# A change to a kernel

A Trainium2 kernel in Tile. Each change is traced through the code before it is run; then its result is given, and at the end why.

## The inputs

From the reference program:

~~~python
D_MODEL = 1024
BATCH = 1
SEQ = 512
DEPTH = 2
D_MIX = D_MODEL
D_POOL = D_MIX // 2
D_SGU = D_MIX // 2
POOL_WINDOWS = (2, 4, 8, 16)
N_POOL_GROUPS = len(POOL_WINDOWS)
POOL_GROUP_DIM = D_POOL // N_POOL_GROUPS
CHUNK = 128
SGU_HEADS = 4
SGU_HEAD_DIM = D_SGU // SGU_HEADS
D_IN = D_POOL + 2 * D_SGU
D_FF = 2816
CONV_WIDTH = 3
N_MOD = 6
DEEPNORM_ALPHA = (2.0 * DEPTH) ** 0.25
DEEPNORM_BETA = (8.0 * DEPTH) ** -0.25
LN_EPS = 1e-5
kernel_name = "hybrid_pool_sgu_convffn_deepnorm_adaln"
_first_inputs = setup_inputs
_narrow_inputs = setup_inputs
~~~

The reference program's inputs, by name, type and shape:

~~~text
x: float32 [1, 512, 1024]
c: float32 [1, 1024]
ada_w: float32 [2, 1024, 6144]
ada_b: float32 [2, 6144]
w_in: float32 [2, 1024, 1536]
pool_w: float32 [2, 4, 128, 128]
pool_scale: float32 [2, 512]
sgu_ln_g: float32 [2, 512]
sgu_ln_b: float32 [2, 512]
sgu_w: float32 [2, 4, 128, 128]
sgu_b: float32 [2, 4, 128]
w_out: float32 [2, 1024, 1024]
ln1_g: float32 [2, 1024]
ln1_b: float32 [2, 1024]
w_up: float32 [2, 1024, 5632]
conv_w: float32 [2, 3, 2816]
conv_b: float32 [2, 2816]
w_down: float32 [2, 2816, 1024]
ln2_g: float32 [2, 1024]
ln2_b: float32 [2, 1024]
~~~

## The kernel

This version passes the check below.

~~~python
from contextlib import ExitStack
import concourse.bass as bass
import concourse.tile as tile
from concourse import mybir
from concourse.masks import make_identity
from concourse._compat import with_exitstack
F32 = mybir.dt.float32
F32R = mybir.dt.float32r
AF = mybir.ActivationFunctionType
ALU = mybir.AluOpType
PSUM = bass.MemoryType.PSUM
P = 128
L = 2
D = 1024
S = 512
KD = D // P
NCH = S // P
DFF = 2816
NFF = DFF // P
HALF = 512
WINDOWS = (2, 4, 8, 16)
ALPHA = (2.0 * L) ** 0.25
EPS = 1e-5
FIRST = ((8, 0), (1,), (9, 2), (3,), (10,), (4,), (11,), (5,))
N_UNITS, N_RAW, N_ADA, N_SPLIT = 29, 4, 3, 6
AHEAD, N_IDLE = 2, (3, 16)
LENT = 12
MIX_FILL, OUT_FILL = (8, 4, 3, 1, 1, 1), (1, 2, 2, 1)
STAGES = ((0, 12), (12, 22))
C_ADAB, C_G1, C_B1, C_G2, C_B2 = 0, 48, 56, 64, 72
C_CW, C_CB, C_PS = 80, 80 + 3 * NFF, 80 + 4 * NFF
N_COLS = C_PS + 4
@with_exitstack
def trunk(ctx: ExitStack, tc: tile.TileContext, a: dict, out: bass.AP):
    nc = tc.nc
    V, G, A, T = nc.vector, nc.gpsimd, nc.scalar, nc.tensor
    const = ctx.enter_context(tc.tile_pool(name="const", bufs=1))
    units = ctx.enter_context(tc.tile_pool(name="units", bufs=N_UNITS))
    wraw = ctx.enter_context(tc.tile_pool(name="wraw", bufs=N_RAW))
    wsplit = ctx.enter_context(tc.tile_pool(name="wsplit", bufs=N_SPLIT))
    hpool = ctx.enter_context(tc.tile_pool(name="hpool", bufs=4))
    rows = ctx.enter_context(tc.tile_pool(name="rows", bufs=2))
    small = ctx.enter_context(tc.tile_pool(name="small", bufs=4))
    psum = ctx.enter_context(tc.tile_pool(name="psum", bufs=8, space=PSUM))
    ctx.enter_context(tc.manual_schedule())
    def unit(name, dt=F32):
        return units.tile([P, HALF], dt, tag="unit", name=name)
    def bank(name):
        return psum.tile([P, HALF], F32, tag="bank", name=name)
    def halves(hf):
        return slice(hf * HALF, (hf + 1) * HALF)
    def load(src, name, f=slice(0, 1024)):
        raw = wraw.tile([P, 1024], F32, tag="raw", name=f"raw_{name}")
        nc.sync.dma_start(raw[:, f], src[:, f])
        return raw
    araw = [const.tile([P, D], F32, name=f"ada{i}") for i in range(N_ADA)]
    xr = [const.tile([P, D], F32, name=f"xr{c}") for c in range(NCH)]
    lent = xr + [rows.tile([P, D], F32, tag="nrow", name=f"lent{i}") for i in range(2)]
    ada_free = araw + lent
    def among(t, ts):
        return any(t is x for x in ts)
    def load_ada(at, own=False):
        raw = next(t for t in ada_free if not own or among(t, araw))
        ada_free[:] = [t for t in ada_free if t is not raw]
        nc.sync.dma_start(raw, a["ada_w"][at])
        return raw
    class Parts:
        def renew(self, name):
            self.tiles = [hpool.tile([P, 4, S], F32R, tag="h", name=f"{name}{i}") for i in range(2)]
        def __getitem__(self, at):
            _, k, t = at
            if isinstance(k, slice):
                return self.tiles[k.start // 4][:, :, t]
            return self.tiles[k // 4][:, k % 4, t]
    hh, hl = Parts(), Parts()
    hh.renew("hh_0")
    hl.renew("hl_0")
    c_in = const.tile([P, KD], F32, name="c_in")
    nc.sync.dma_start(c_in, a["c"])
    cols = [const.tile([P, N_COLS], F32, name=f"cols{l}") for l in range(L)]
    rcnt = const.tile([P, 16], F32, name="rcnt")
    ident = const.tile([P, P], F32, name="ident")
    make_identity(nc, ident)
    c_th = const.tile([P, KD], F32, name="c_th")
    A.activation(c_th, c_in, AF.Tanh, scale=0.5)
    ident_r = const.tile([P, P], F32R, name="ident_r")
    V.tensor_copy(ident_r, ident)
    ones = const.tile([P, P], F32, name="ones")
    V.memset(ones, 1.0)
    V.scalar_tensor_tensor(c_th, c_th, 1.0, c_in, op0=ALU.add, op1=ALU.mult)
    c2 = const.tile([P, D], F32, name="c2")
    def spread(to, col, second=A.copy):
        for hf in range(2):
            ps = bank("spread")
            for j in range(4):
                k = 4 * hf + j
                T.transpose(ps[:, j * P : (j + 1) * P], col[:, k : k + 1].to_broadcast([P, P]), ident)
            (second if hf else A.copy)(to[:, halves(hf)], ps)
    idle = bank("idle")
    def idle_mms(n):
        for i in range(n):
            T.matmul(idle, ident_r, ident_r.unsqueeze(1).to_broadcast([P, 4, P]), start=True, stop=True)
    idle_mms(N_IDLE[0])
    spread(c2, c_th, V.tensor_copy)
    idle_mms(N_IDLE[1])
    neg_half = const.tile([P, 1], F32, name="neg_half")
    V.memset(neg_half, -0.5)
    sgc, sbc = [const.tile([P, L, 4], F32, name=n) for n in ("sgc", "sbc")]
    modc = [const.tile([P, 48], F32, name=f"modc{l}") for l in range(L)]
    order = []
    for l in range(L):
        w_in = (0, 1, 2, 3, 8, 9, 10, 11) if l else [i for f in FIRST for i in f]
        order += [("w_in", (l, i)) for i in (*w_in, *(i for i in range(4, 8) if i not in w_in))]
        order += [("w_out", (l, hf, i)) for hf in range(2) for i in range(4)]
        for j0, j1 in STAGES:
            order += [("w_up", (l, j, gv)) for j in range(j0, j1) for gv in range(2)]
            order += [("w_down", (l, hf, i)) for hf in range(2) for i in range(j0 // 2, j1 // 2)]
    raws, ready = [], []
    count = {"load": 0, "split": 0, "live": 0, "ahead": 0}
    def wload(n=1):
        for _ in range(n):
            i = count["load"]
            if i < len(order):
                name, at = order[i]
                raws.append(load(a[name][at], f"{name}{i}", slice(0, 1024) if i else halves(0)))
                count["load"] += 1
    def wsplit_next(in_units, defer):
        i = count["split"]
        if i == count["load"]:
            wload()
        raw = raws.pop(0)
        parts = []
        for hf in range(2):
            if in_units:
                src = raw[:, halves(hf)]
                hi, lo = unit(f"whi{i}_{hf}", F32R), unit(f"wlo{i}_{hf}", F32R)
                parts.append((hi, lo, 4 * hf))
            else:
                src = raw
                hi = wsplit.tile([P, 1024], F32R, tag="whi", name=f"whi{i}")
                lo = wsplit.tile([P, 1024], F32R, tag="wlo", name=f"wlo{i}")
                parts = [(hi, lo, 0), (hi, lo, 0)]
            def split(f, lo=lo, src=src, hi=hi):
                A.copy(hi[:, f], src[:, f])
                def lower():
                    V.tensor_tensor(lo[:, f], src[:, f], hi[:, f].bitcast(F32), op=ALU.subtract)
                if defer is None:
                    lower()
                else:
                    defer.append(lower)
            if i:
                split(slice(0, src.shape[-1]))
            else:
                split(halves(0))
                defer.append(lambda: split(halves(1)))
            if not in_units:
                break
        def at(k, n=1):
            hi, lo, k0 = parts[k // 4]
            w = slice((k - k0) * P, (k - k0 + n) * P)
            return hi[:, w], lo[:, w]
        count["split"] += 1
        count["live"] += not in_units
        ready.append((at, in_units))
    def refill(n=1, defer=None, in_units=False):
        for _ in range(n):
            if count["split"] < len(order) and (in_units or count["live"] < N_SPLIT):
                wsplit_next(in_units, defer)
                while count["load"] < min(len(order), count["split"] + count["ahead"]):
                    wload()
    def get():
        assert ready, count
        return ready.pop(0)
    def free(w):
        count["live"] -= not w[1]
    def mm3(ps, w, x, start, stop):
        T.matmul(ps, w[0], x[0], start=start, stop=False)
        T.matmul(ps, w[0], x[1], start=False, stop=False)
        T.matmul(ps, w[1], x[0], start=False, stop=stop)
    def mix_loads(l):
        tiles = [unit(f"{n}{l}") for n in ("poolw", "wst", "sb")]
        nc.sync.dma_start(tiles[0], a["pool_w"][l])
        nc.sync.dma_start(tiles[1], a["sgu_w"][l])
        nc.sync.dma_start(tiles[2], a["sgu_b"][l : l + 1, :].partition_broadcast(P))
        return tiles
    def first_mix_loads():
        tiles = mix_loads(0)
        with nc.allow_non_contiguous_dma(reason="columns of the gating norm"):
            for t, n in ((sgc, "sgu_ln_g"), (sbc, "sgu_ln_b")):
                for i in range(L):
                    nc.sync.dma_start(t[:, i, :], a[n][i].rearrange("(h d) -> d h", h=4))
        nc.sync.dma_start(cols[1], a["cols"][1])
        return tiles
    ada = [(0, v) for v in (2, 4, 3, 5)] + [(1, v) for v in (1, 0, 2, 4, 3, 5)]
    ada = [(l, v, n) for l, v in ada for n in range(KD)]
    ada_raw, ada_due, gates = [], [], {}
    ada_at = {"load": 0, "step": 0}
    def ada_sum(l, v, n, raw):
        o = 8 * v + n
        V.scalar_tensor_tensor(
            raw, raw, 0.5, c2, op0=ALU.mult, op1=ALU.mult, accum_out=modc[l][:, o : o + 1]
        )
        ada_free.append(raw)
    def ada_load(keep=0, most=9):
        for _ in range(most):
            i = ada_at["load"]
            own = i >= (24 if mixed else LENT)
            if i >= len(ada) or sum(1 for t in ada_free if not own or among(t, araw)) <= keep:
                return
            ada_raw.append(load_ada(ada[i], own))
            ada_at["load"] += 1
    mixed = []
    def hand_over():
        for c in range(NCH):
            nc.sync.dma_start(xr[c], a["x"][c * P : (c + 1) * P, :])
        mixed.append(True)
        ada_free[:] = [t for t in ada_free if among(t, araw)]
        for i in range(4):
            t = hpool.tile([P, 4, S], F32, tag="h", name=f"lent_h{i}").rearrange("p a b -> p (a b)")
            ada_free.extend([t[:, :D], t[:, D:]])
    def ada_flush(now=False):
        for due in ada_due:
            due[0] += 1
        while ada_due and (now or ada_due[0][0] >= 2):
            _, l, v = ada_due.pop(0)
            gates[l, v] = rows.tile([P, D], F32, tag="gate", name=f"gate{l}_{v}")
            spread(gates[l, v], modc[l][:, 8 * v : 8 * v + 8])
    def pump(n=1, upto=None):
        for _ in range(n):
            i = ada_at["step"]
            if i >= len(ada) or (upto is not None and ada[i][:2] not in upto):
                return
            ada_load(1)
            l, v, n_ = ada[i]
            ada_sum(l, v, n_, ada_raw.pop(0))
            if n_ == KD - 1:
                o = slice(8 * v, 8 * v + 8)
                V.tensor_tensor(modc[l][:, o], modc[l][:, o], cols[l][:, C_ADAB + 8 * v : C_ADAB + 8 * v + 8], op=ALU.add)
                if v in (2, 5):
                    ada_due.append([0, l, v])
            ada_at["step"] += 1
    def weave(gens, side=()):
        gens, side = list(gens), list(side)
        while gens or side:
            gens = [g for g in gens if next(g, 0) is None]
            if side:
                side.pop(0)()
    def affine_cols(l, sub, g, b):
        o = 24 * sub
        t_, s_ = modc[l][:, o : o + 8], modc[l][:, o + 8 : o + 16]
        ca = const.tile([P, KD], F32, name=f"A{l}_{sub}")
        cb = const.tile([P, KD], F32, name=f"B{l}_{sub}")
        V.tensor_scalar(ca, s_, 1.0, None, op0=ALU.add)
        V.tensor_tensor(cb, ca, b, op=ALU.mult)
        V.tensor_tensor(cb, cb, t_, op=ALU.add)
        V.tensor_tensor(ca, ca, g, op=ALU.mult)
        return ca, cb
    def rstd_of(st, name):
        mv = small.tile([P, 2], F32, tag="mv", name=f"mv_{name}")
        V.bn_aggr(mv, st)
        rs = small.tile([P, 1], F32, tag="rs", name=f"rs_{name}")
        V.tensor_scalar(rs, mv[:, 1:2], EPS, None, op0=ALU.add)
        G.tensor_tensor(rs, rs, neg_half, op=ALU.pow)
        return mv, rs
    def affine_norm(t, mv, rs, g, b, pieces=1, after=None):
        V.scalar_tensor_tensor(t, t, mv[:, 0:1], g, op0=ALU.subtract, op1=ALU.mult)
        n = t.shape[-1] // pieces
        for f in (slice(i * n, (i + 1) * n) for i in range(pieces)):
            V.scalar_tensor_tensor(t[:, f], t[:, f], rs, b[:, f], op0=ALU.mult, op1=ALU.add)
            if after:
                after(f)
    def residual(ps, c, hf, gate, f=slice(0, HALF), scale=None):
        t = unit(f"res{c}_{hf}")
        x = xr[c][:, halves(hf)][:, f]
        V.tensor_tensor(t[:, f], ps[:, f], gate[:, halves(hf)][:, f], op=ALU.mult)
        if scale is None:
            V.tensor_tensor(x, t[:, f], x, op=ALU.add)
        else:
            V.scalar_tensor_tensor(x, x, scale, t[:, f], op0=ALU.mult, op1=ALU.add)
    def turn(c, tag):
        ps = [bank(f"tr_{tag}{c}_{hf}") for hf in range(2)]
        for k in range(KD):
            T.transpose(ps[k // 4][:, (k % 4) * P : (k % 4 + 1) * P], xr[c][:, k * P : (k + 1) * P], ident)
        return ps
    def modulate(c, ps, tag, AB):
        ca, cb = AB
        cs = slice(c * P, (c + 1) * P)
        for hf in range(2):
            ks = slice(4 * hf, 4 * hf + 4)
            tmp = unit(f"ht_{tag}{c}_{hf}")
            for j in range(4):
                k, w = 4 * hf + j, slice(j * P, (j + 1) * P)
                A.activation(tmp[:, w], ps[hf][:, w], AF.Identity, bias=cb[:, k : k + 1], scale=ca[:, k : k + 1])
            t3 = tmp.rearrange("p (j t) -> p j t", j=4)
            A.copy(hh[:, ks, cs], t3)
            V.tensor_tensor(hl[:, ks, cs], t3, hh[:, ks, cs].bitcast(F32), op=ALU.subtract)
            yield
    later = []
    def next_residuals(grow, brow):
        for c in range(NCH):
            for row, op in ((grow, ALU.mult), (brow, ALU.add)):
                later.append(lambda c=c, row=row, op=op: V.tensor_tensor(xr[c], xr[c], row, op=op))
    def one_later():
        if later:
            later.pop(0)()
    def norm_rows(l, which):
        g = rows.tile([P, D], F32, tag="nrow", name=f"g{which}{l}")
        b = rows.tile([P, D], F32, tag="nrow", name=f"b{which}{l}")
        for t, n in ((g, "g"), (b, "b")):
            nc.sync.dma_start(t, a[f"ln{which}_{n}"][l : l + 1, :].partition_broadcast(P))
        return g, b
    def scaled(ts):
        for t in ts:
            A.activation(t, t, AF.Copy, scale=ALPHA)
        return ts
    def pair_mms(ps, c, w, act, i, n, f=slice(0, HALF)):
        cs = slice(c * P, (c + 1) * P)
        for j in range(2):
            ah, al = act[i + j]
            wh, wl = (t[:, f] for t in w[0](4 * j, 4))
            T.matmul(ps[:, f], ah[:, cs], wh, start=i + j == 0, stop=False)
            T.matmul(ps[:, f], ah[:, cs], wl, start=False, stop=False)
            T.matmul(ps[:, f], al[:, cs], wh, start=False, stop=i + j == n - 1)
    def project(act, hf, name, after):
        ps = [bank(f"{name}{hf}_{c}") for c in range(NCH)]
        n = len(act)
        for i in range(0, n, 2):
            w = get()
            for c in range(NCH):
                pair_mms(ps[c], c, w, act, i, n)
            free(w)
            ada_flush()
            after(i)
        return ps
    def project_and_norm(act, ps0, gate, tag, AB, scale=None):
        n = len(act)
        ws = [get() for _ in range(n // 2)]
        wload(count["split"] + 4 - count["load"])
        sts = [small.tile([P, 2, 6], F32, tag="st2", name=f"st{tag}{c}") for c in range(NCH)]
        lows = []
        def half(ps, c, hf):
            residual(ps, c, hf, gate, scale=scale)
            V.bn_stats(sts[c][:, hf, :], xr[c][:, halves(hf)])
        def split(n):
            refill(min(n, 4 - len(ready)), lows)
            while lows:
                lows.pop(0)()
        half(ps0[0], 0, 0)
        half(ps0[1], 1, 0)
        for c in range(NCH):
            ps = bank(f"{tag}pj1_{c}")
            for i in range(0, n, 2):
                pair_mms(ps, c, ws[i // 2], act, i, n)
                if c == NCH - 1:
                    free(ws[i // 2])
            if c == NCH - 1:
                split(2)
            before = modulate(c - 1, turn(c - 1, tag), tag, AB) if c else None
            half(ps, c, 1)
            mv, rs = rstd_of(sts[c], f"{tag}{c}")
            if c + 2 < NCH:
                half(ps0[c + 2], c + 2, 0)
            elif c == NCH - 1:
                split(1)
            V.tensor_scalar(xr[c], xr[c], mv[:, 0:1], rs, op0=ALU.subtract, op1=ALU.mult)
            if before:
                weave([before])
            if c == NCH - 1:
                split(4)
    def project_and_end(act, ps0, gate, grow, brow):
        n = len(act)
        ws = [get() for _ in range(n // 2)]
        sts = {}
        def stats(c, q):
            V.bn_stats(sts[c][:, q, :], xr[c][:, q * 256 : (q + 1) * 256])
        def first_half(c):
            sts[c] = small.tile([P, 4, 6], F32, tag="st4", name=f"end{c}")
            residual(ps0[c], c, 0, gate)
        def first_stats(c):
            stats(c, 0)
            stats(c, 1)
        for c in range(NCH):
            first_half(c)
        for c in range(NCH):
            first_stats(c)
        for c in range(NCH):
            parts = TOK if c == NCH - 1 else (slice(0, HALF),)
            for f in parts:
                ps = bank(f"end{c}_{f.start}")
                for i in range(0, n, 2):
                    pair_mms(ps, c, ws[i // 2], act, i, n, f)
                residual(ps, c, 1, gate, f=f)
                for q in range(f.start // 256, f.stop // 256):
                    stats(c, 2 + q)
            mv, rs = rstd_of(sts[c], f"end{c}")
            def store(f):
                nc.sync.dma_start(out[c * P : (c + 1) * P, f], xr[c][:, f])
            affine_norm(xr[c], mv, rs, grow, brow, 2, store)
    TOK = (slice(0, 256), slice(256, S))
    def feature_mms(ps, w, ts_=slice(0, S), ks=range(KD)):
        for k in ks:
            mm3(ps[:, ts_], w[0](k), (hh[:, k, ts_], hl[:, k, ts_]), k == 0, k == KD - 1)
    def after_norm(name, tag, AB):
        tiles = []
        for i in range(4):
            if i == 2:
                last = turn(NCH - 1, tag)
            tiles.append((bank(f"{name}{i}"), get()))
            feature_mms(*tiles[i], TOK[0])
        weave([modulate(NCH - 1, last, tag, AB)])
        refill(2)
        for ps, w in tiles:
            feature_mms(ps, w, TOK[1])
            free(w)
        return [ps for ps, w in tiles]
    A0 = const.tile([P, KD], F32, name="A0_0")
    B0 = const.tile([P, KD], F32, name="B0_0")
    scale_b = const.tile([P, KD], F32, name="scale_b")
    def first_load(k):
        if k >= KD:
            ada_load(1, 4)
            return
        raw = [load_ada((0, 1, k))]
        if k == 0:
            nc.sync.dma_start(cols[0], a["cols"][0])
        raw.append(load_ada((0, 0, k)))
        x = unit(f"xT{k}")
        nc.sync.dma_start(x, a["xT"][k])
        wload(len(FIRST[k]))
        if k == 0:
            nc.sync.dma_start(raws[0][:, halves(1)], a["w_in"][0, FIRST[0][0]][:, halves(1)])
        firsts.append((x, raw))
        if k == 1:
            nc.sync.dma_start(rcnt, a["rcnt"])
    def first_h(k, x, raw):
        o = slice(k, k + 1)
        for v in range(2):
            ada_sum(0, 1 - v, k, raw[v])
            if k > 1 and v == 0:
                first_lo(k - 1)
        if k:
            for to, v, b in ((A0, 8, scale_b), (B0, 0, cols[0][:, C_ADAB : C_ADAB + 8])):
                A.activation(to[:, o], modc[0][:, v + k : v + k + 1], AF.Identity, bias=b[:, o])
        else:
            V.tensor_tensor(A0[:, o], modc[0][:, 8:9], scale_b[:, o], op=ALU.add)
            V.tensor_tensor(B0[:, o], modc[0][:, o], cols[0][:, C_ADAB : C_ADAB + 1], op=ALU.add)
        A.activation(hh[:, k, :], x, AF.Identity, bias=B0[:, o], scale=A0[:, o])
        A.activation(x, x, AF.Identity, bias=B0[:, o], scale=A0[:, o])
    def first_lo(k):
        V.tensor_tensor(hl[:, k, :], firsts[k][0], hh[:, k, :].bitcast(F32), op=ALU.subtract)
    def first_w(k, defer=None):
        for i in FIRST[k]:
            refill(1, defer, in_units=3 < i < 8)
    v_ps = [bank(f"v0_{c}") for c in range(NCH)]
    a_ps, a_w, v_w, u_w, firsts, late = [], [], [], [], [], []
    for k in range(2):
        first_load(k)
    V.tensor_scalar(scale_b, cols[0][:, C_ADAB + 8 : C_ADAB + 16], 1.0, None, op0=ALU.add)
    refill(1, late)
    first_h(0, *firsts[0])
    late.pop(0)()
    second = late.pop(0)
    refill(1, late)
    first_lo(0)
    late.pop(0)()
    second()
    for k in range(KD):
        first_load(k + 2)
        old = len(a_ps)
        for i in FIRST[k]:
            if i >= 8:
                v_w.append(get())
            elif i < 4:
                a_ps.append(bank(f"a0_{i}"))
                a_w.append(get())
            else:
                u_w.append(get())
        if k + 1 < KD:
            first_w(k + 1, late)
            first_h(k + 1, *firsts[k + 1])
            for f in late:
                f()
            late.clear()
        else:
            first_lo(k)
        for ps, w in zip(a_ps[old:], a_w[old:]):
            for i in range(k):
                mm3(ps, w[0](i), (hh[:, i, :], hl[:, i, :]), i == 0, False)
        products = []
        for ps, w in zip(a_ps, a_w):
            wh, wl = w[0](k)
            products.append((ps, wh, wl, hh[:, k, :], hl[:, k, :], False))
        wh, wl = v_w[-1][0](4 * (k % 2), 4)
        for c in range(NCH):
            cs = slice(c * P, (c + 1) * P)
            products.append((v_ps[c], wh, wl, hh[:, k, cs], hl[:, k, cs], True))
        if k == 0:
            products = products[1:] + products[:1]
        for ps, wh, wl, h, _, turned in products:
            for i, w in enumerate((wh, wl)):
                x, y = (h, w) if turned else (w, h)
                T.matmul(ps, x, y, start=k == 0 and i == 0, stop=False)
        for ps, wh, wl, _, h, turned in products:
            x, y = (h, wh) if turned else (wh, h)
            T.matmul(ps, x, y, start=False, stop=k == KD - 1)
        if k % 2:
            free(v_w[-1])
    for w in a_w:
        free(w)
    ready[:0] = u_w
    done = a_ps
    def v_mms(ps, w, k):
        wh, wl = w[0](4 * (k % 2), 4)
        for c in range(NCH):
            cs = slice(c * P, (c + 1) * P)
            T.matmul(ps[c], hh[:, k, cs], wh, start=k == 0, stop=False)
            T.matmul(ps[c], hh[:, k, cs], wl, start=False, stop=False)
            T.matmul(ps[c], hl[:, k, cs], wh, start=False, stop=k == KD - 1)
    count["ahead"] = AHEAD
    wload(2)
    for l in range(L):
        col = cols[l]
        fill = () if l else ((0, 2), (0, 4), (0, 3))
        if l:
            done = after_norm(f"in{l}_", f"n2_{l - 1}_", AB1)
            refill(3)
            poolw, wst, sb = mix_loads(l)
            next_residuals(grow2, brow2)
        at, lows = [], []
        for g in range(4):
            at.append(unit(f"at{g}"))
            A.copy(at[g], done[g])
            if l == 0 and g % 2:
                count["ahead"] = 0
                refill(1, lows)
                count["ahead"] = AHEAD
        mix, pooled = [None] * 8, []
        def pool_group(g):
            w, s = WINDOWS[g], at[g]
            if w == 2:
                n = unit(f"ws{g}")
                V.tensor_tensor(n[:, 1:], s[:, : S - 1], s[:, 1:], op=ALU.subtract)
                V.memset(n[:, :1], 0.0)
                pooled.append(n)
                return
            for i in range(g + 1):
                d = 1 << i
                n = unit(f"ws{g}_{i}")
                V.tensor_tensor(n[:, d:], s[:, d:], s[:, : S - d], op=ALU.add)
                V.tensor_copy(n[:, :d], s[:, :d])
                s = n
            V.scalar_tensor_tensor(s[:, : w - 1], s[:, : w - 1], float(w), rcnt[:, : w - 1], op0=ALU.mult, op1=ALU.mult)
            V.scalar_tensor_tensor(s, at[g], -float(w), s, op0=ALU.mult, op1=ALU.add)
            pooled.append(s)
        psc = small.tile([P, 4], F32, tag="psc", name=f"psc{l}")
        for g in range(4):
            V.tensor_scalar(psc[:, g : g + 1], col[:, C_PS + g : C_PS + g + 1], 1.0 / WINDOWS[g], None, op0=ALU.mult)
        def pool_mix(g):
            ps = bank(f"pm{g}")
            T.matmul(ps, poolw[:, g * P : (g + 1) * P], pooled[g], start=True, stop=True)
            sc = psc[:, g : g + 1]
            mix[g] = unit(f"mh{g}", F32R), unit(f"ml{g}", F32R)
            A.activation(mix[g][0], ps, AF.Copy, scale=sc)
            yield
            V.scalar_tensor_tensor(
                mix[g][1], ps, sc, mix[g][0].bitcast(F32), op0=ALU.mult, op1=ALU.subtract
            )
        vn = []
        def v_norm(c, ps):
            t = unit(f"v{c}")
            vn.append(t)
            nm, ss = [small.tile([P, 1], F32, tag=n, name=f"{n}{l}_{c}") for n in ("vnm", "vss")]
            A.activation(t, ps, AF.Gelu_apprx_tanh, accum_out=nm)
            A.activation(nm, nm, AF.Copy, scale=-1.0 / HALF)
            A.activation(ps, t, AF.Square, bias=nm, accum_out=ss)
            yield
            G.tensor_scalar(ss, ss, 1.0 / HALF, EPS, op0=ALU.mult, op1=ALU.add)
            G.tensor_tensor(ss, ss, neg_half, op=ALU.pow)
            G.tensor_tensor(nm, nm, ss, op=ALU.mult)
            yield
            A.activation(t, t, AF.Identity, bias=nm, scale=ss)
        zb = unit(f"zb{l}")
        def z_bias():
            ps = bank(f"rw{l}")
            T.matmul(ps, ones, wst, start=True, stop=True)
            yield
            for h in range(4):
                o = slice(h * P, (h + 1) * P)
                V.scalar_tensor_tensor(zb[:, o], ps[:, o], sbc[:, l, h : h + 1], sb[:, o], op0=ALU.mult, op1=ALU.add)
        z_ps = []
        def z_mix(h):
            z = unit(f"z{h}")
            V.scalar_tensor_tensor(
                z.rearrange("p (c t) -> p c t", c=NCH),
                z_ps[h].rearrange("p (c t) -> p c t", c=NCH),
                sgc[:, l, h : h + 1],
                zb[:, h * P : (h + 1) * P].unsqueeze(1).to_broadcast([P, NCH, P]),
                op0=ALU.mult,
                op1=ALU.add,
            )
            V.tensor_tensor(z, z, u[h], op=ALU.mult)
            mix[4 + h] = unit(f"mh{4 + h}", F32R), unit(f"ml{4 + h}", F32R)
            A.copy(mix[4 + h][0], z)
            yield
            V.tensor_tensor(mix[4 + h][1], z, mix[4 + h][0].bitcast(F32), op=ALU.subtract)
        def z_mms():
            for h in range(4):
                z_ps.append(bank(f"z{h}"))
                for c in range(NCH):
                    T.matmul(
                        z_ps[h][:, c * P : (c + 1) * P],
                        vn[c][:, h * P : (h + 1) * P],
                        wst[:, h * P : (h + 1) * P],
                        start=True,
                        stop=True,
                    )
        u = []
        def u_tile(i):
            w, ps = get(), bank(f"u{i}")
            feature_mms(ps, w)
            free(w)
            ada_flush()
            u.append(unit(f"u{i}"))
            return ps
        def u_gelu(i, ps):
            A.activation(u[i], ps, AF.Gelu_apprx_tanh)
        def step(gens):
            return [g for g in gens if next(g, 0) is None]
        def lower_triangles():
            w3 = wst.rearrange("p (h t) -> p h t", h=4)
            G.affine_select(
                out=w3, in_=w3, pattern=[[0, 4], [1, P]], compare_op=ALU.is_ge, fill=0.0, base=0, channel_multiplier=-1
            )
        if l:
            lower_triangles()
            v_ps = [bank(f"v{l}_{c}") for c in range(NCH)]
            for k in range(KD):
                if k % 2 == 0:
                    w = get()
                v_mms(v_ps, w, k)
                if k % 2:
                    free(w)
                    pool_group(k // 2)
                    one_later()
                    refill(1)
            weave([v_norm(c, v_ps[c]) for c in range(NCH)])
            for i in range(4):
                ps = u_tile(i)
                refill(1)
                u_gelu(i, ps)
                work = []
                if i == 0:
                    work = [z_bias()]
                if i == 2:
                    z_mms()
                    work = [z_mix(0), z_mix(1), pool_mix(0), pool_mix(1)]
                if i == 3:
                    work = [pool_mix(2), pool_mix(3), z_mix(2), z_mix(3)]
                weave(work)
                one_later()
        else:
            pump(MIX_FILL[0] - 1, fill)
            poolw, wst, sb = first_mix_loads()
            lower_triangles()
            pump(1, fill)
            pool_group(0)
            norms = step([v_norm(c, v_ps[c]) for c in range(NCH)])
            ps = u_tile(0)
            pool_group(1)
            lows.pop(0)()
            pump(MIX_FILL[1], fill)
            norms = step(norms)
            u_gelu(0, ps)
            wload()
            ps = u_tile(1)
            step(norms)
            u_gelu(1, ps)
            pool_group(2)
            lows.pop(0)()
            wload()
            ps = u_tile(2)
            zbias = z_bias()
            next(zbias)
            pms = step([pool_mix(0), pool_mix(1)])
            u_gelu(2, ps)
            pool_group(3)
            next(zbias, 0)
            refill(1)
            ps = u_tile(3)
            hand_over()
            step(pms)
            pump(MIX_FILL[2], fill)
            pms = step([pool_mix(2), pool_mix(3)])
            u_gelu(3, ps)
            refill(1, late)
            z_mms()
            pump(MIX_FILL[3], fill)
            late.pop()()
            step(pms)
            refill(1, late)
            zs = step([z_mix(0), z_mix(1)])
            late.pop()()
            pump(MIX_FILL[4], fill)
            step(zs)
            refill(1, late)
            zs = step([z_mix(2), z_mix(3)])
            late.pop()()
            pump(MIX_FILL[5], fill)
            step(zs)
        def after_out(i):
            refill(1)
            pump(OUT_FILL[i // 2] if l == 0 else 1, fill)
        ps0 = project(mix, 0, f"out{l}_", after_out)
        pump(len(ada), fill)
        ada_flush(True)
        if l == 0:
            hh.renew("hh")
            hl.renew("hl")
        AB = affine_cols(l, 1, col[:, C_G1 : C_G1 + 8], col[:, C_B1 : C_B1 + 8])
        project_and_norm(mix, ps0, gates[l, 2], f"n1_{l}_", AB, None if l else ALPHA)
        grow, brow = norm_rows(l, 1)
        more = l + 1 < L
        for s, (j0, j1) in enumerate(STAGES):
            act = []
            def pair(j, pg, pv):
                y = unit(f"y{j}")
                cw = C_CW + 3 * j
                A.activation(
                    y, pg, AF.Identity, bias=col[:, C_CB + j : C_CB + j + 1], scale=col[:, cw + 2 : cw + 3]
                )
                yield
                V.scalar_tensor_tensor(
                    y[:, 1:], pg[:, : S - 1], col[:, cw + 1 : cw + 2], y[:, 1:], op0=ALU.mult, op1=ALU.add
                )
                V.scalar_tensor_tensor(
                    y[:, 2:], pg[:, : S - 2], col[:, cw : cw + 1], y[:, 2:], op0=ALU.mult, op1=ALU.add
                )
                A.activation(y, y, AF.Gelu_apprx_tanh)
                yield
                V.tensor_tensor(y, y, pv, op=ALU.mult)
                gh, gl = unit(f"gh{j}", F32R), unit(f"gl{j}", F32R)
                A.copy(gh, y)
                yield
                V.tensor_tensor(gl, y, gh.bitcast(F32), op=ALU.subtract)
                act.append((gh, gl))
            fill = ((l, 5), (l + 1, 1), (l + 1, 0)) if s == 0 else ((l + 1, 2), (l + 1, 4), (l + 1, 3))
            side = [refill, lambda: pump(1, fill)]
            j = j0
            if s == 0:
                up = after_norm(f"up{l}_", f"n1_{l}_", AB)
                next_residuals(grow, brow)
                weave([pair(0, *up[:2]), pair(1, *up[2:])], side * 4)
                scaled((grow, brow))
                j = 2
            while j < j1:
                up = []
                for gv in range(2):
                    w = get()
                    up.append(bank(f"up{gv}"))
                    feature_mms(up[gv], w)
                    free(w)
                ada_flush()
                weave([pair(j, *up)], side * 2)
                j += 1
                one_later()
            if s == 1:
                grow2, brow2 = norm_rows(l, 2)
                if more:
                    later.append(lambda: scaled((grow2, brow2)))
            def after_down(i):
                one_later()
                refill(1)
                pump(1, fill)
            ps0 = project(act, 0, f"down{l}_{s}_", after_down)
            pump(len(ada), fill)
            ada_flush(True)
            if s == 0:
                for c in range(NCH):
                    residual(ps0[c], c, 0, gates[l, 5])
                ps1 = project(act, 1, f"down{l}_{s}_", after_down)
                for c in range(NCH):
                    residual(ps1[c], c, 1, gates[l, 5])
        AB1 = affine_cols(l + 1, 0, col[:, C_G2 : C_G2 + 8], col[:, C_B2 : C_B2 + 8]) if more else None
        if more:
            project_and_norm(act, ps0, gates[l, 5], f"n2_{l}_", AB1)
        else:
            project_and_end(act, ps0, gates[l, 5], grow2, brow2)
def _layout(i):
    import numpy as np
    f = {k: np.asarray(v) for k, v in i.items()}
    def col(v):
        return v.reshape(L, -1, P).transpose(0, 2, 1)
    cw = f["conv_w"].reshape(L, 3, NFF, P).transpose(0, 3, 2, 1).reshape(L, P, 3 * NFF)
    cols = [col(f[n]) for n in ("ada_b", "ln1_g", "ln1_b", "ln2_g", "ln2_b")]
    cols += [cw, col(f["conv_b"]), col(f["pool_scale"])]
    w_in = f["w_in"]
    w_au = w_in[:, :, :1024].reshape(L, KD, P, 8, P).transpose(0, 3, 2, 1, 4).reshape(L, 8, P, 1024)
    w_v = w_in[:, :, 1024:].reshape(L, 4, 2, P, HALF).transpose(0, 1, 3, 2, 4).reshape(L, 4, P, 1024)
    def by_half(w):
        n = w.shape[1] // (2 * P)
        return w.reshape(L, n, 2, P, 2, HALF).transpose(0, 4, 1, 3, 2, 5).reshape(L, 2, n, P, 1024)
    t = {
        "x": f["x"][0],
        "xT": f["x"][0].T.reshape(KD, P, S),
        "c": f["c"].reshape(KD, P).T,
        "cols": np.concatenate(cols, axis=2),
        "ada_w": f["ada_w"].reshape(L, D, 6, KD, P).transpose(0, 2, 3, 4, 1),
        "w_in": np.concatenate([w_au, w_v], axis=1),
        "pool_w": f["pool_w"].transpose(0, 2, 1, 3).reshape(L, P, 512),
        "sgu_w": f["sgu_w"].transpose(0, 3, 1, 2).reshape(L, P, 512),
        "sgu_b": f["sgu_b"].reshape(L, 512),
        "sgu_ln_g": f["sgu_ln_g"],
        "sgu_ln_b": f["sgu_ln_b"],
        "w_out": by_half(f["w_out"]),
        "w_up": f["w_up"].reshape(L, KD, P, 2, NFF, P).transpose(0, 4, 3, 2, 1, 5).reshape(L, NFF, 2, P, 1024),
        "w_down": by_half(f["w_down"]),
        "rcnt": np.broadcast_to(1.0 / np.arange(1, 17, dtype=np.float32), (P, 16)),
    }
    for n in ("ln1_g", "ln1_b", "ln2_g", "ln2_b"):
        t[n] = f[n]
    return {k: np.ascontiguousarray(v) for k, v in t.items()}
def kernel(**inputs):
    import concourse.bacc as _bacc
    from concourse.bass_utils import run_bass_kernel_spmd as _run
    nc = _bacc.Bacc("TRN2", target_bir_lowering=False, num_devices=1)
    arrays, args = {}, {}
    for name, v in _layout(inputs).items():
        arrays[f"in_{name}_dram"] = v
        args[name] = nc.dram_tensor(f"in_{name}_dram", v.shape, mybir.dt.from_np(v.dtype), kind="ExternalInput").ap()
    out = nc.dram_tensor("out_dram", (S, D), F32, kind="ExternalOutput").ap()
    with tile.TileContext(nc) as tc:
        trunk(tc, args, out)
    r = _run(nc, [arrays], core_ids=[0])
    return r.results[0]["out_dram"].reshape(1, S, D)
~~~

## The check

Each version is built for the chip and then run in the instruction-level simulator with its race detector on. The run must end, and the outputs must be finite and agree with the reference within bounds. A version can fail by a data race, a semaphore race, a deadlock, NaN or inf, wrong values, a read of memory that it has not written, or a refusal by the build. The simulator fills memory that was never written with NaN and refuses most reads of bytes that still belong to an earlier tile. Tile gives a tile its slot at its first write; tiles of one tag take their slots in the order in which the code first writes them, while other ready work may be reordered; a deadlock over slots is found when the kernel is built.

## Change 1, to the kernel above

~~~diff
--- before.py
+++ after.py
@@ -21,7 +21,12 @@
 WINDOWS = (2, 4, 8, 16)
 ALPHA = (2.0 * L) ** 0.25
 EPS = 1e-5
-FIRST = ((8, 0), (1,), (9, 2), (3,), (10,), (4,), (11,), (5,))
+FIRST_LOADS = ("k", 8, "k", 0, "k", 1, 2, 3, 9, "k", 10, "k", "k", "k", "k", 4, 5, 11)
+FIRST = tuple(i for i in FIRST_LOADS if i != "k")
+FIRST_STEPS = (
+    "s0 t0 c0 h0 d0 e0 s1 x0 f0 l0 t1 c1 d1 h1 s2 x1 l1 t2 c2 d2 c3 h2 d3 c4 x2 d4 c5 l2 s3 t3 c6 d5 d6 h3 s4 "
+    "x3 l3 t4 s5 h4 t5 x4 l4 s6 h5 x5 t6 l5 s7 h6 x6 t7 l6 c7 h7 d7 c8 x7 d8 c9 l7 d9"
+)
 N_UNITS, N_RAW, N_ADA, N_SPLIT = 29, 4, 3, 6
 AHEAD, N_IDLE = 2, (3, 16)
 LENT = 12
@@ -109,7 +114,7 @@
     modc = [const.tile([P, 48], F32, name=f"modc{l}") for l in range(L)]
     order = []
     for l in range(L):
-        w_in = (0, 1, 2, 3, 8, 9, 10, 11) if l else [i for f in FIRST for i in f]
+        w_in = (0, 1, 2, 3, 8, 9, 10, 11) if l else list(FIRST)
         order += [("w_in", (l, i)) for i in (*w_in, *(i for i in range(4, 8) if i not in w_in))]
         order += [("w_out", (l, hf, i)) for hf in range(2) for i in range(4)]
         for j0, j1 in STAGES:
@@ -416,99 +421,102 @@
     A0 = const.tile([P, KD], F32, name="A0_0")
     B0 = const.tile([P, KD], F32, name="B0_0")
     scale_b = const.tile([P, KD], F32, name="scale_b")
-    def first_load(k):
-        if k >= KD:
-            ada_load(1, 4)
-            return
-        raw = [load_ada((0, 1, k))]
-        if k == 0:
-            nc.sync.dma_start(cols[0], a["cols"][0])
-        raw.append(load_ada((0, 0, k)))
-        x = unit(f"xT{k}")
-        nc.sync.dma_start(x, a["xT"][k])
-        wload(len(FIRST[k]))
-        if k == 0:
-            nc.sync.dma_start(raws[0][:, halves(1)], a["w_in"][0, FIRST[0][0]][:, halves(1)])
-        firsts.append((x, raw))
-        if k == 1:
-            nc.sync.dma_start(rcnt, a["rcnt"])
-    def first_h(k, x, raw):
-        o = slice(k, k + 1)
-        for v in range(2):
-            ada_sum(0, 1 - v, k, raw[v])
-            if k > 1 and v == 0:
-                first_lo(k - 1)
-        if k:
-            for to, v, b in ((A0, 8, scale_b), (B0, 0, cols[0][:, C_ADAB : C_ADAB + 8])):
-                A.activation(to[:, o], modc[0][:, v + k : v + k + 1], AF.Identity, bias=b[:, o])
+    v_ps = [bank(f"v0_{c}") for c in range(NCH)]
+    a_ps, firsts, lows, late = [], [], [], []
+    weights, had, used, there = [], {}, {}, []
+    def first_loads():
+        while had["load"] < len(FIRST_LOADS):
+            if FIRST_LOADS[had["load"]] == "k":
+                k = len(firsts)
+                if len(ada_free) < 2:
+                    return
+                raw = [load_ada((0, 1, k))]
+                if k == 0:
+                    nc.sync.dma_start(cols[0], a["cols"][0])
+                raw.append(load_ada((0, 0, k)))
+                x = unit(f"xT{k}")
+                nc.sync.dma_start(x, a["xT"][k])
+                firsts.append((x, raw))
+            else:
+                if count["load"] == N_RAW + had["low"]:
+                    return
+                wload()
+                if count["load"] == 1:
+                    nc.sync.dma_start(raws[0][:, halves(1)], a["w_in"][0, FIRST[0]][:, halves(1)])
+                if count["load"] == 2:
+                    nc.sync.dma_start(rcnt, a["rcnt"])
+            had["load"] += 1
+            if had["load"] == len(FIRST_LOADS):
+                ada_load(1, 4)
+    def first_mms():
+        for k in range(KD):
+            for i, (w, which) in enumerate(weights):
+                if which == "u" or (which == "v" and k // 2 != FIRST[i] - 8):
+                    continue
+                ps = v_ps if which == "v" else [a_ps[FIRST[i]]]
+                for hp, wp in (("h", "c"), ("h", "d"), ("l", "c")):
+                    wn = wp + str(i) if i or not k else {"c": "e0", "d": "f0"}[wp]
+                    if (k, i, hp, wp) in used or hp + str(k) not in there or wn not in there:
+                        continue
+                    used[k, i, hp, wp] = True
+                    ht = hh if hp == "h" else hl
+                    for c, bank_ in enumerate(ps):
+                        n = had.setdefault((which, c if which == "v" else i), 0)
+                        first, last = n == 0, n == 3 * KD - 1
+                        had[which, c if which == "v" else i] += 1
+                        if which == "v":
+                            T.matmul(
+                                bank_, ht[:, k, c * P : (c + 1) * P], w[0](4 * (k % 2), 4)[wp == "d"], start=first, stop=last
+                            )
+                        else:
+                            T.matmul(bank_, w[0](k)[wp == "d"], ht[:, k, :], start=first, stop=last)
+                if which == "v" and sum(1 for u_ in used if u_[1] == i) == 6 and k % 2:
+                    if ("free", i) not in had:
+                        had["free", i] = True
+                        free(w)
+    def first_step(step):
+        kind, n = step[0], int(step[1:])
+        o = slice(n, n + 1)
+        if kind in "st":
+            ada_sum(0, "ts".index(kind), n, firsts[n][1]["st".index(kind)])
+        elif kind == "h":
+            if n:
+                for to, v, b in ((A0, 8, scale_b), (B0, 0, cols[0][:, C_ADAB : C_ADAB + 8])):
+                    A.activation(to[:, o], modc[0][:, v + n : v + n + 1], AF.Identity, bias=b[:, o])
+            else:
+                V.tensor_tensor(A0[:, o], modc[0][:, 8:9], scale_b[:, o], op=ALU.add)
+                V.tensor_tensor(B0[:, o], modc[0][:, o], cols[0][:, C_ADAB : C_ADAB + 1], op=ALU.add)
+            A.activation(hh[:, n, :], firsts[n][0], AF.Identity, bias=B0[:, o], scale=A0[:, o])
+        elif kind == "x":
+            A.activation(firsts[n][0], firsts[n][0], AF.Identity, bias=B0[:, o], scale=A0[:, o])
+        elif kind == "l":
+            V.tensor_tensor(hl[:, n, :], firsts[n][0], hh[:, n, :].bitcast(F32), op=ALU.subtract)
+        elif kind == "c":
+            i = FIRST[n]
+            refill(1, lows, in_units=3 < i < 8)
+            if i < 4:
+                a_ps.append(bank(f"a0_{i}"))
+            weights.append((ready.pop(), "a" if i < 4 else "u" if i < 8 else "v"))
         else:
-            V.tensor_tensor(A0[:, o], modc[0][:, 8:9], scale_b[:, o], op=ALU.add)
-            V.tensor_tensor(B0[:, o], modc[0][:, o], cols[0][:, C_ADAB : C_ADAB + 1], op=ALU.add)
-        A.activation(hh[:, k, :], x, AF.Identity, bias=B0[:, o], scale=A0[:, o])
-        A.activation(x, x, AF.Identity, bias=B0[:, o], scale=A0[:, o])
-    def first_lo(k):
-        V.tensor_tensor(hl[:, k, :], firsts[k][0], hh[:, k, :].bitcast(F32), op=ALU.subtract)
-    def first_w(k, defer=None):
-        for i in FIRST[k]:
-            refill(1, defer, in_units=3 < i < 8)
-    v_ps = [bank(f"v0_{c}") for c in range(NCH)]
-    a_ps, a_w, v_w, u_w, firsts, late = [], [], [], [], [], []
-    for k in range(2):
-        first_load(k)
+            for _ in range(2 if 3 < FIRST[n] < 8 else 1):
+                lows.pop(0)()
+            had["low"] += kind == "f" or (kind == "d" and n > 0)
+        if kind not in "stx":
+            there.append(step)
+            first_mms()
+        first_loads()
+    had.update(load=0, low=0)
+    count["ahead"] = -len(order)
+    first_loads()
     V.tensor_scalar(scale_b, cols[0][:, C_ADAB + 8 : C_ADAB + 16], 1.0, None, op0=ALU.add)
-    refill(1, late)
-    first_h(0, *firsts[0])
-    late.pop(0)()
-    second = late.pop(0)
-    refill(1, late)
-    first_lo(0)
-    late.pop(0)()
-    second()
-    for k in range(KD):
-        first_load(k + 2)
-        old = len(a_ps)
-        for i in FIRST[k]:
-            if i >= 8:
-                v_w.append(get())
-            elif i < 4:
-                a_ps.append(bank(f"a0_{i}"))
-                a_w.append(get())
-            else:
-                u_w.append(get())
-        if k + 1 < KD:
-            first_w(k + 1, late)
-            first_h(k + 1, *firsts[k + 1])
-            for f in late:
-                f()
-            late.clear()
-        else:
-            first_lo(k)
-        for ps, w in zip(a_ps[old:], a_w[old:]):
-            for i in range(k):
-                mm3(ps, w[0](i), (hh[:, i, :], hl[:, i, :]), i == 0, False)
-        products = []
-        for ps, w in zip(a_ps, a_w):
-            wh, wl = w[0](k)
-            products.append((ps, wh, wl, hh[:, k, :], hl[:, k, :], False))
-        wh, wl = v_w[-1][0](4 * (k % 2), 4)
-        for c in range(NCH):
-            cs = slice(c * P, (c + 1) * P)
-            products.append((v_ps[c], wh, wl, hh[:, k, cs], hl[:, k, cs], True))
-        if k == 0:
-            products = products[1:] + products[:1]
-        for ps, wh, wl, h, _, turned in products:
-            for i, w in enumerate((wh, wl)):
-                x, y = (h, w) if turned else (w, h)
-                T.matmul(ps, x, y, start=k == 0 and i == 0, stop=False)
-        for ps, wh, wl, _, h, turned in products:
-            x, y = (h, wh) if turned else (wh, h)
-            T.matmul(ps, x, y, start=False, stop=k == KD - 1)
-        if k % 2:
-            free(v_w[-1])
-    for w in a_w:
-        free(w)
-    ready[:0] = u_w
+    for step in FIRST_STEPS.split():
+        first_step(step)
+    for w, which in weights:
+        if which == "a":
+            free(w)
+    ready[:0] = [w for w, which in weights if which == "u"]
     done = a_ps
+    ada_load(1, 4)
     def v_mms(ps, w, k):
         wh, wl = w[0](4 * (k % 2), 4)
         for c in range(NCH):
~~~

### Trace

1. The diff, hunk by hunk.
   - Constants: `FIRST` becomes flat, (8,0,1,2,3,9,10,4,5,11). `FIRST_LOADS` and `FIRST_STEPS` are new.
   - `order`: the layer 0 `w_in` list takes `list(FIRST)`.
   - First projection: `first_load`, `first_h`, `first_lo`, `first_w` and the k loop give way to `first_loads`, `first_mms`, `first_step`. These touch tags `raw` (4), `whi`/`wlo` (6 each), `unit` (29), `h` (4), `bank` (8), the nine `ada_free` tiles, and columns of `modc[0]`, `A0`, `B0`.
   - Tail: a-weights are freed, u-weights go back to `ready`, and `ada_load(1, 4)` runs.

2. Order list. `FIRST` has ten entries, and 6 and 7 are appended, giving 12 as before. After the steps `split` = 10 and `load` = 10 are expected. The following `wload(2)` then fetches 6 and 7. `ready` holds weights 4 and 5, and the two refills at g = 1 and 3 add 6 and 7, so `u_tile(0..3)` gets them in order.

3. Initial loads. `ada_free` starts with 9 tiles. k0 leaves 7, w0, k1 leaves 5, w1, k2 leaves 3, then w2 and w3. At the fifth weight `count["load"] == N_RAW + had["low"]` is 4 == 4, so it returns. `raws[0]` gets its second half right after load 1, and `rcnt` comes after load 2. `count["ahead"] = -len(order)` keeps `refill` from loading by itself.

4. Later loads. Does any step reach its data before its load is issued?
   - f0 makes low 1: load 5. d1 makes low 2: load 6 (weight 9), then k3, where free tiles are 3 + 4 = 7, leaving 5.
   - Weight 10 meets 6 == 4 + 2 and stops. t2 brings free to 7; d2 makes low 3: load 7, then k4, k5, k6 leave 1. k7 waits.
   - s3 makes free 2, so k7 loads. By then low is 5 (f0, d1 to d4), so loads 8 and 9 follow, and 9 == 4 + 5 stops. d5 gives load 10.
   - c5 needs load 6, c6 load 7, c7 load 8, c8 load 9, c9 load 10: all earlier. s3 needs k3, s4 k4, s7 k7: all earlier. The fallback `if i == count["load"]: wload()` never fires, so the cursor and the count do not diverge. At d5 `ada_load(1, 4)` finds 9 - 16 + 8 = 1 free tile and returns.

5. Raw slots. The load with index 4 + n is written only once raw n has had its last lowering call, since `low` rises on f0 and on d1 onward. Its readers precede the new load in the code, so the release does not depend on anything issued after the waiting DMA.

6. Deferred list. c0 puts `lower` and the half-1 split in `lows`. d0 pops the first; e0 copies hi half 1 and appends its `lower`; f0 pops that. c1/d1 to c4/d4 pair one to one. c5 and c6 queue two, and d5, d6 pop them in that order. c7 is `in_units`, with two lowers, and d7 pops `2 if 3 < FIRST[n] < 8`; d8 does likewise; c9/d9 is one. The list ends empty. `split` and `lower` bind `hi`, `lo`, `src` by default arguments or per call, so no half takes the other's tiles.

7. Column steps. `s` sums v = 1 from `raw[0]`, loaded by `load_ada((0, 1, k))`; `t` sums v = 0 from `raw[1]`. Every s and t stands before its h. For n > 0, h reads `modc[0]` columns 8 + n and n. Each h precedes its x, and each x its l (h4 t5 x4 l4; h7 d7 c8 x7 d8 c9 l7), so `hh` is made from the unmodified x and `hl` from the affine one. `scale_b` is computed before the steps, from `cols[0]` loaded at k0.

8. Matmul first trips. At h0: k = 0, i = 0, pair (h, c), with c0 in `there`; four `v_ps` matmuls with n = 0, so start. At d0 comes (h, d). For k = 1, i = 0 the keys are e0 and f0, which match hi and lo of half 1, chosen by `w[0](4 * (k % 2), 4)`. Can k = 1 read half 1 early? h1 comes after f0, and the key test holds anyway. At c1, `a_ps[0]` is created before `first_mms`, and (k0, h, c1) starts that bank.

9. Middle trip. At c4, `a_ps` has four entries, indexed by `FIRST[i]` = 0 to 3 in append order. h0, h1, h2 and l0, l1 are present, so five products go in (three h·c, two l·c). The first has n = 0, and d4 adds three. `used` prevents repeats. Start is per bank, in one accumulation group per bank, so no `first_mm` clears another group's bits; the PSUM page of the Trainium skill makes that clearing bank-wide, and four v plus four a tiles take eight separate banks.

10. Last trip. Each a bank receives 8 k times 3 = 24 products, the last at l7 with n = 23, stop. v receives weights 0, 5, 6, 9 with six each, also 24; the last is k = 7, (h, d) at d9. Both match `n == 3 * KD - 1`. The skill's TensorE page states matmuls complete in program order, so accumulation order is safe; reordering the sums changes only rounding.

11. Split slots. Seven non-unit weights come before c7, and 6 slots exist. Is `live` below 6 at c6? Weight 0 has its sixth use at l1 with k = 1 odd, so `free` runs; live is 5 at c6 and then 6. `whi6` can take weight 0's slot, whose last readers are earlier. At c9, weights 5 (done at l3) and 6 (done at l5) are freed, so live is 4. `ready.pop()` therefore always takes the weight just appended. Weight 9 frees at d9 when k = 7 makes six. Does a free get missed by finishing on an even k? In all four cases the sixth use has odd k.

12. Other slots. `bank`: idle and spread tiles have no later accessor, so 8 suffice. `unit`: 8 xT plus 8 for the two in-unit weights is 16 of 29. `h`: hh0, hl0, hh1, hl1 are the only four. No new operand kind appears: matmuls take F32R SBUF operands, and Vector and Scalar take SBUF only.

13. Lent tiles. After the steps all nine are free and `ada_load(1, 4)` loads 4. The pumps consume 7 + 1 + 4 = 12 before `hand_over`, which equals `LENT`; entries from 12 on use only `araw`. So no pending row sits in `xr` when the x rows arrive. With an empty `ada_raw` all three `araw` are free, more than keep 1, so `ada_raw.pop(0)` finds an item.

14. Names. `late` exists as an empty list for the later `refill(1, late)`. `lows` is rebound per layer, and `step` is rebound by its `def` before use. `a_w`, `v_w`, `u_w`, `second` have no remaining readers. No increment or wait is written by hand, and every dependency runs through tile accesses.

15. Weighing. No place closed on a fault. The riskiest new access is the k = 1 read of weight 0's second half by `first_mms`, closed by `{"c": "e0", "d": "f0"}[wp]` tested against `there`. Next is the slot reuse at c6, closed by the `free(w)` at l1. The forecast is that this version passes.

Verdict before the run: it passes the check (chance of passing: 92 in 100).

### Result

The version passed the check. It also gave the right result on a Trainium2 chip.

## Why change 1 passed

A near version read memory that it had not written, or went out of bounds:

~~~text
RuntimeError: Attempt to read data for sbuf tensor cols0_96 (id: 20) accessed memory that's uninitialized
~~~

From that version to this one:

~~~diff
--- before.py
+++ after.py
@@ -508,6 +508,6 @@
     had.update(load=0, low=0)
     count["ahead"] = -len(order)
+    first_loads()
     V.tensor_scalar(scale_b, cols[0][:, C_ADAB + 8 : C_ADAB + 16], 1.0, None, op0=ALU.add)
-    first_loads()
     for step in FIRST_STEPS.split():
         first_step(step)
~~~

The place that could most easily break is the start of the new load routine. `cols[0]` is filled only inside `first_loads`, by `nc.sync.dma_start(cols[0], a["cols"][0])` in the `k == 0` branch. The next statement that needs it is `V.tensor_scalar(scale_b, cols[0][:, C_ADAB + 8 : C_ADAB + 16], 1.0, None, op0=ALU.add)`. In the passing version, `first_loads()` stands right after `count["ahead"] = -len(order)` and before that read. Tile therefore sees a write, then a read, and orders them.

The near version differs only in having `first_loads()` after the `V.tensor_scalar` line. There the read of `cols[0]` is issued before any write of it exists, so no dependency on the DMA can be recorded. Its message names `cols0_96` as uninitialized, which fits this read alone: no other read of `cols[0]` precedes the loads.

The rule comes from the code and the message: Tile derives a dependency from accesses in program order, and the simulator refuses most reads of bytes never written, this one included. What the near version does on a chip was not run.

The other ordering risks close too. `wn in there` withholds each product until its operand part is issued. The test `count["load"] == N_RAW + had["low"]` holds back a fifth raw load until `f0`.

The trace in hindsight. The forecast was right. Step 7 touches the deciding place: "`scale_b` is computed before the steps, from `cols[0]` loaded at k0". It names writer and reader but does not quote that `first_loads()` precedes the read, which is all the near version changes. Step 15 ranks the k = 1 read of weight 0 as riskiest instead.

Step 13 is false in "entries from 12 on use only `araw`". That holds until `hand_over`; afterwards the limit is `24 if mixed else LENT`, so entries 12 to 23 may also use the `lent_h` tiles. The conclusion about `xr` stands.

Recounted and right: ten first loads, 24 products per bank, four live split weights at c9, twelve pumps before `hand_over`. The pass settles the slot and order doubts for this program.

To carry over. When a change gathers scattered loads into one routine, check that its first call stands before every statement that reads a tile only that routine fills, including set-up arithmetic outside the step list.
